# A change to a kernel

A Trainium2 kernel in raw Bass. Each change is traced through the code before it is run; then its result is given, and at the end why.

## The inputs

From the reference program:

~~~python
D_MODEL = 1024
BATCH = 1
SEQ = 1024
DEPTH = 1
CHUNK = 64
Q_BLOCK = 128
D_PLE = 256
D_MIX = D_MODEL
RET_WIDTH = D_MIX // 2
RET_HEADS = 4
RET_HEAD_DIM = RET_WIDTH // RET_HEADS
MLA_HEADS = 4
MLA_NOPE_DIM = 128
MLA_ROPE_DIM = 64
MLA_V_DIM = (D_MIX - RET_WIDTH) // MLA_HEADS
MLA_QK_DIM = MLA_NOPE_DIM + MLA_ROPE_DIM
Q_LORA = 256
KV_LORA = 128
D_FF = -(-8 * D_MODEL // (3 * 256)) * 256
ROPE_BASE = 10000.0
RMS_EPS = 1e-6
GN_EPS = 1e-5
IN_SIZES = (RET_WIDTH, RET_WIDTH, RET_WIDTH, RET_WIDTH, Q_LORA, KV_LORA, MLA_ROPE_DIM)
IN_COLS = sum(IN_SIZES)
IN_SPLITS = tuple(int(v) for v in np.cumsum(IN_SIZES)[:-1])
kernel_name = "hybrid_retention_mla_block"
_drawn_inputs = setup_inputs
def setup_inputs(seed: int = 0) -> dict:
    key = jax.random.key(seed)
    ks = jax.random.split(key, 20)
    f32 = jnp.float32
    def w(k, shape, fan_in):
        return jax.random.normal(k, shape, f32) * (fan_in ** -0.5)
    def gain(k, shape):
        return 1.0 + 0.02 * jax.random.normal(k, shape, f32)
    start = jax.random.randint(ks[2], (BATCH, 1), 0, 4096, dtype=jnp.int32)
    positions = (start + jnp.arange(SEQ, dtype=jnp.int32)[None, :]).astype(jnp.int32)
    return {
        "x": jax.random.normal(ks[0], (BATCH, SEQ, D_MODEL), f32),
        "p": jax.random.normal(ks[1], (DEPTH, BATCH, SEQ, D_PLE), f32),
        "positions": positions,
        "mix_norm_g": gain(ks[3], (DEPTH, D_MODEL)),
        "w_in": w(ks[4], (DEPTH, D_MODEL, IN_COLS), D_MODEL),
        "q_norm_g": gain(ks[5], (DEPTH, Q_LORA)),
        "w_uq": w(ks[6], (DEPTH, Q_LORA, MLA_HEADS * MLA_QK_DIM), Q_LORA),
        "kv_norm_g": gain(ks[7], (DEPTH, KV_LORA)),
        "w_ukv": w(ks[8], (DEPTH, KV_LORA, MLA_HEADS * (MLA_NOPE_DIM + MLA_V_DIM)), KV_LORA),
        "w_o": w(ks[9], (DEPTH, D_MIX, D_MODEL), D_MIX),
        "ffn_norm_g": gain(ks[10], (DEPTH, D_MODEL)),
        "w_ffn_gate": w(ks[11], (DEPTH, D_MODEL, D_FF), D_MODEL),
        "w_ffn_up": w(ks[12], (DEPTH, D_MODEL, D_FF), D_MODEL),
        "w_ffn_down": w(ks[13], (DEPTH, D_FF, D_MODEL), D_FF),
        "ple_norm_g": gain(ks[14], (DEPTH, D_MODEL)),
        "w_ple_gate": w(ks[15], (DEPTH, D_MODEL, D_MODEL), D_MODEL),
        "w_ple_proj": w(ks[16], (DEPTH, D_PLE, D_MODEL), D_PLE),
        "final_norm_g": gain(ks[17], (D_MODEL,)),
    }
def setup_inputs(seed=0):
    import zlib
    import numpy as np
    out = dict(_drawn_inputs(seed))
    spreads = {}
    factors = {'mix_norm_g': 3.549,
     'q_norm_g': 8.0,
     'kv_norm_g': 8.0,
     'ffn_norm_g': 4.538,
     'ple_norm_g': 8.0,
     'final_norm_g': 2.872}
    for name, (base, spread) in spreads.items():
        noise = np.random.default_rng([zlib.crc32(name.encode()), seed]).standard_normal(out[name].shape)
        drawn = base * np.exp(spread * noise) if base else spread * noise
        out[name] = __import__('jax').numpy.asarray(drawn.astype(out[name].dtype))
    for name, factor in factors.items():
        out[name] = (out[name] * factor).astype(out[name].dtype)
    return out
~~~

## The kernel

This version passes the check below. Parts that the changes do not touch are left out, as marked.

~~~python
from contextlib import ExitStack
import numpy as np
import concourse.bass as bass
from concourse import mybir
F32 = mybir.dt.float32
F32R = mybir.dt.float32r
I32 = mybir.dt.int32
U16 = mybir.dt.uint16
ALU = mybir.AluOpType
ACT = mybir.ActivationFunctionType
AXX = mybir.AxisListType.X
P = 128
S = 1024
D = 1024
T = S // P
# ... lines 16 to 57 left out
def build(nc, t_in, out):
    ctx = ExitStack()
    with ctx:
        def sb(name, shape, dt=F32):
            return ctx.enter_context(nc.sbuf_tensor(name, shape, dt))
        def sem(name):
            return ctx.enter_context(nc.semaphore(name))
        X = sb("X", [P, T * D])
# ... lines 66 to 72 left out
        GB = sb("GB", [P, D])
# ... lines 74 to 77 left out
        PIH = sb("PIH", [P, 1])
        GNE = sb("GNE", [P, 1])
        ST = sb("ST", [P, 128])
        GK = sb("GK", [P, 3 * K])
        PS = ctx.enter_context(nc.psum_tensor("PS", [P, 8, HALF], F32))
        ident = CST[:, C_IDENT:C_IDENT + P]
        X3 = X[:, :].rearrange("p (t n) -> p t n", t=T)
# ... lines 85 to 90 left out
        def tmp(a, n):
            return TMP[:, a:a + n]
        def bank(b, n=HALF):
            return PS[:, b, 0:n]
# ... lines 95 to 110 left out
        s_warm, w_even_hi, w_even_lo = sem("s_warm"), sem("w_even_hi"), sem("w_even_lo")
        s_x = [sem(f"s_x{i}") for i in range(4)]
# ... lines 113 to 121 left out
        def raw(m):
            return RAW[:, (m % 4) * 1024:(m % 4) * 1024 + 1024]
# ... lines 124 to 127 left out
        def split_hi(e, m, dst, src, more=0):
            arrived(e, m, more * 4)
            nc.scalar.copy(dst, src).then_inc(w_hi, 1)
        def split_lo(e, m, dst, hi, src, more=0):
# ... lines 132 to 143 left out
        def mixed_hi(gains, g, c, src, n=HALF):
# ... lines 145 to 148 left out
        def mixed_lo(gains, g, c, src, n=HALF):
# ... lines 150 to 154 left out
        def product(dst, tile, slot, n=HALF, before=None):
            tok = slice(tile * P, tile * P + P)
            for k in range(K):
                if before:
                    before(k)
                w_h, w_l = big(slot, 0, k, n), big(slot, 1, k, n)
                nc.tensor.matmul(dst, HTH[:, k, tok], w_h, start=(k == 0), stop=False)
                nc.tensor.matmul(dst, HTH[:, k, tok], w_l, start=False, stop=False)
                last = nc.tensor.matmul(dst, HTL[:, k, tok], w_h, start=False, stop=(k == K - 1))
            return last
# ... lines 165 to 186 left out
        def turned_hi(e, s, t):
            e.wait_ge(s.turned, t + 1)
            for j in range(2):
                src = bank(2 * (t % 2) + j).rearrange("p (k n) -> p k n", k=4)
                nc.scalar.copy(HTH[:, 4 * j:4 * j + 4, t * P:t * P + P], src).then_inc(s.hi, 1)
        def turned_lo(e, s, t):
            for j in range(2):
                e.wait_ge(s.hi, 2 * t + j + 1)
                src = bank(2 * (t % 2) + j).rearrange("p (k n) -> p k n", k=4)
# ... lines 196 to 247 left out
        def pool_setup(e):
            nc.gpsimd.memset(IDLE, 0.0).then_inc(s_setup, 1)
            nc.gpsimd.memset(NEGH[:, :], -0.5).then_inc(s_setup, 1)
            nc.gpsimd.memset(PIH[:, :], float(np.pi / 2)).then_inc(s_setup, 1)
            nc.gpsimd.memset(GNE[:, :], GN_EPS).then_inc(s_setup, 1)
            e.wait_ge(s_setup, 4)
        def pool_1(e):
            pool_setup(e)
            def latent_rstd(t):
# ... lines 257 to 262 left out
                nc.gpsimd.tensor_tensor(c, ST[:, 16 + 2 * t:18 + 2 * t], NEGH[:, 0:2], ALU.pow).then_inc(lat_rstd, 1)
# ... lines 264 to 268 left out
        def act_1(e):
            def squares(t):
                e.wait_ge(s_x[t % 4], 16 * (t // 4 + 1))
# ... lines 272 to 274 left out
            def high(t, k=0, n=K):
                e.wait_ge(s_e[t % 4], 16 * (t // 4 + 1))
                d = slice(t * P, t * P + P)
                nc.scalar.copy(HTH[:, k:k + n, d], rows_turned(t)[:, k:k + n]).then_inc(n_mix.hi, n // 4)
# ... lines 279 to 286 left out
            nc.scalar.activation(ST[:, 120:121], PIH[:, 0:1], ACT.Square).then_inc(s_warm, 1)
# ... lines 288 to 310 left out
        def latent_squares(e, t):
# ... lines 312 to 317 left out
            nc.scalar.activation(SINK_Q, b[:, 0:QL], ACT.Square, scale=r, accum_out=ST[:, 16 + 2 * t:17 + 2 * t]).then_inc(ckv_out, 1)
            nc.scalar.activation(SINK_KV, b[:, QL:QL + KVL], ACT.Square, scale=r,
                                 accum_out=ST[:, 17 + 2 * t:18 + 2 * t]).then_inc(ckv_out, 1)
# ... lines 321 to 343 left out
        def tables_act(e):
# ... lines 345 to 348 left out
            nc.scalar.activation(COS, turns, ACT.Sin, bias=PIH[:, 0:1], scale=-1.0).then_inc(s_sin, 1)
# ... lines 350 to 409 left out
        def pe_1(e):
# ... lines 411 to 416 left out
            for t in range(T):
                e.wait_ge(n_mix.lo, 2 * t + 2 if t else 1)
                product(bank(LAT_AT[t], MLA_IN), t, 1, MLA_IN, first if t == 0 else None).then_inc(lat_done, 1)
        z_proj, z_out = sem("z_proj"), sem("z_out")
# ... lines 421 to 430 left out
        NR = HEADS * T
# ... lines 432 to 459 left out
        def latents_turn(e, t):
# ... lines 461 to 465 left out
            if t in W_QK_AT:
                e.wait_ge(a_w_lo, W_QK_AT.index(t) + 1)
# ... lines 468 to 470 left out
        def latents_hi(e, t):
            if t == 0:
                e.wait_ge(z_proj, NR - T)
# ... lines 474 to 492 left out
        def latent_values(e, t):
            free, count = ((z_out, 2 * NR), (qk_out, NR))[t] if t < 2 else (b_v_out, t - 1)
# ... lines 495 to 497 left out
        def rotary_turn(e, t):
            free, count = ((r_probs, NR), (gn_rows, NR - 1), (r_state, states_before(NR)), (gn_rows, NR),
                           (b_qr, 1), (b_qr, 4), (b_ab, 14), (b_ab, 16))[t]
            e.wait_ge(b_qs, t + 1)
            e.wait_ge(free, count)
            for h in range(HEADS):
                last = nc.tensor.transpose(PS[:, TURN_BANK[t], h * P:h * P + P], QS[t % 2][:, h * P:h * P + P], ident)
            last.then_inc(b_turn, 1)
# ... lines 506 to 521 left out
        def rotary_high(e, t, engine):
# ... lines 523 to 525 left out
            elif t == 1:
# ... lines 527 to 536 left out
        def value_rows(e, t):
            e.wait_ge(b_v, t + 1)
            nc.scalar.copy(VALL[:, t], bank(VALUE_BANK[t])).then_inc(b_v_out, 1)
        def rotary_rows(e, t):
            e.wait_ge(b_turn, t + 1)
            nc.scalar.copy(QRA[:, :, t * P:t * P + P],
                           bank(TURN_BANK[t]).rearrange("p (h n) -> p h n", h=HEADS)).then_inc(b_qr, 1)
        def pe_2(e):
            e.wait_ge(s_ident, 16)
# ... lines 546 to 559 stand in the diff
                u = s - 1
                if 0 <= u < NR:
                    e.wait_ge(rot, 3 * u + 2)
                    if u:
                        e.wait_ge(qk_out, u)
                    nc.tensor.transpose(PS[:, B_T, 0:P], Z(u)[:, 0:P], ident)
                    nc.tensor.transpose(PS[:, B_T, P:2 * P], Z(u)[:, P:2 * P], ident).then_inc(qk_turned, 1)
# ... lines 567 to 597 left out
            rotary_turn(e, 0)
        def act_2(e):
            for s in range(NR + 1):
                if s - NR + T in W_QK_AT:
                    query_weights_hi(e, W_QK_AT.index(s - NR + T))
                if s < NR:
                    e.wait_ge(z_proj, s + 1)
# ... lines 605 to 607 left out
                    b = PS[:, 4 + s % 2]
# ... lines 609 to 614 left out
                if 0 <= u < NR:
# ... lines 616 to 619 left out
                    nc.scalar.copy(QKT[u % 2], bank(B_T, 2 * P)).then_inc(qk_out, 1)
                if s < NR - T and s % 2 == 0:
                    head, c = s // T, s % T // 2
                    if head:
                        e.wait_ge(z_proj, head * T)
                    arrived(e, M_RET + 4 + 4 * head + c)
                    e.wait_ge(s_rawb[c], 16 * (head + 2))
                    mixed_hi(GK, (head + 1) % 2, c, raw(c))
# ... lines 628 to 661 left out
        def dve_2(e):
            e.wait_ge(s_sin, 2)
            e.wait_ge(s_const, 16 * 5)
            for s in range(NR + 3):
                if s - NR + T in W_QK_AT:
                    query_weights_lo(e, W_QK_AT.index(s - NR + T))
# ... lines 668 to 698 left out
                if 0 <= u < NR:
                    e.wait_ge(r_okv, u + 1)
                    nc.vector.bn_stats(ST[:, 68:74], bank(B_O[u % 2], P)).then_inc(gn_stats, 1)
# ... lines 702 to 708 left out
                    elif carried(u):
                        nc.vector.tensor_copy(STATE, bank(B_KV, P)).then_inc(r_state, 1)
                    nc.vector.bn_aggr(ST[:, 64:66], ST[:, 68:74]).then_inc(gn_stats, 1)
# ... lines 712 to 716 left out
                    nc.vector.tensor_scalar(ON[u % 2], bank(B_O[u % 2], P), ST[:, 64:65], ST[:, 66:67],
                                            ALU.subtract, ALU.mult).then_inc(gn_rows, 1)
                if s < NR - T and s % 2 == 0:
                    head, c = s // T, s % T // 2
                    if head:
                        e.wait_ge(z_proj, head * T)
                    e.wait_ge(w_hi, M_RET + 4 + 4 * head + c + 1)
                    mixed_lo(GK, (head + 1) % 2, c, raw(c))
# ... lines 725 to 727 left out
        b_w, b_w_lo, b_v, b_v_out = sem("b_w"), sem("b_w_lo"), sem("b_v"), sem("b_v_out")
        b_q, b_ab, b_rot, b_qs, b_turn, b_qr = (sem("b_q"), sem("b_ab"), sem("b_rot"), sem("b_qs"),
                                                sem("b_turn"), sem("b_qr"))
        q_w, a_w, a_w_lo = sem("q_w"), sem("a_w"), sem("a_w_lo")
        b_qh, o_w_hi, o_w_lo = sem("b_qh"), sem("o_w_hi"), sem("o_w_lo")
        a_proj, a_hi, a_lo = sem("a_proj"), sem("a_hi"), sem("a_lo")
        a_scores, a_max, a_bias = sem("a_scores"), sem("a_max"), sem("a_bias")
# ... lines 735 to 740 stand in the diff
        WQ = [WF[:, WS + p * 1024:WS + p * 1024 + 1024].rearrange("p (h k n) -> p h k n", h=HEADS, k=2) for p in range(2)]
        WR = [WF[:, WS + 2048 + p * 1024:WS + 2560 + p * 1024].rearrange("p (k n) -> p k n", k=2) for p in range(2)]
        WV = [WF[:, WS + 2560 + p * 1024:WS + 3072 + p * 1024] for p in range(2)]
# ... lines 744 to 749 left out
        PT = [tmp(2048, 1024), tmp(3072, 1024)]
        VH = GB[:, :].rearrange("p (t n) -> p t n", t=T)
# ... lines 752 to 776 left out
        W_QK_AT = (3, 5)
        def query_weights(e, pair):
            if pair == 0:
                e.wait_ge(s_att, 64)
            e.wait_ge(lat_lo, W_QK_AT[pair])
            for i in range(2):
                for k in range(2):
                    last = nc.tensor.matmul(W_QK_BANK[:, i, k], RAWU[:, 2 * pair + i, k], RAWK[:, 2 * pair + i],
                                            start=True, stop=True)
            last.then_inc(q_w, 1)
        def query_weights_hi(e, pair):
            e.wait_ge(q_w, pair + 1)
            nc.scalar.copy(WQ[0][:, 2 * pair:2 * pair + 2], W_QK_BANK).then_inc(a_w, 1)
# ... lines 790 to 793 left out
        def latent_weights_hi(e, t):
            if t == 2:
                e.wait_ge(s_att, 64)
                nc.scalar.copy(WR[0], RAWR).then_inc(b_w, 1)
            if t == 4:
                nc.scalar.copy(WV[0], RAWV).then_inc(b_w, 1)
# ... lines 800 to 806 left out
        def act_3a(e):
            for t in range(2, T):
                if t < T - 1:
# ... lines 810 to 822 stand in the diff
        def dve_3a(e):
            for t in range(4, T - 1):
                rotary_products(e, t)
                rotary_low(e, t - 2)
# ... lines 827 to 838 stand in the diff
        def pe_3a(e):
            for t in range(4, T):
                latent_queries(e, t)
                latent_values(e, t)
                if t == T - 1:
                    e.wait_ge(b_qr, 2)
# ... lines 845 to 863 stand in the diff
            three(query_bank(h, b), [([WQ[x][:, h, k] for x in range(2)], [CT[y][:, k, blk] for y in range(2)])
                                     for k in range(2)]).then_inc(a_proj, 1)
        def queries_hi(e, h, b):
            e.wait_ge(a_proj, h * 2 + b + 1)
            blk = slice(b * HALF, (b + 1) * HALF)
            nc.scalar.copy(QT[h % 2][0][:, blk], query_bank(h, b)).then_inc(a_hi, 1)
        def queries_lo(e, h, b):
            e.wait_ge(a_hi, h * 2 + b + 1)
            blk = slice(b * HALF, (b + 1) * HALF)
            nc.vector.tensor_tensor(QT[h % 2][1][:, blk], query_bank(h, b), QT[h % 2][0][:, blk].bitcast(F32),
                                    ALU.subtract).then_inc(a_lo, 1)
# ... lines 875 to 877 left out
        def score_banks(t):
            nb, n = seen(t)
            return PS[:, SCORE_BANK[t]:SCORE_BANK[t] + nb, 0:n]
        def value_part(h, j):
            return VH[:, j] if h == HEADS - 1 else VALL[:, j, h * HD:(h + 1) * HD]
# ... lines 883 to 892 stand in the diff
            tok = slice(t * P, t * P + P)
            q_h, q_l = QT[h % 2]
            nb, width = seen(t)
            for c in range(nb):
                blk = slice(c * width, c * width + max(width, 2 * P))
                dst = bank(SCORE_BANK[t] + c, max(width, 2 * P))
                for i, (a, b) in enumerate(((q_h, KT[0]), (q_h, KT[1]), (q_l, KT[0]), (QRA[:, h], KR[0]), (QRA[:, h], KR[1]))):
                    last = nc.tensor.matmul(dst, a[:, tok], b[:, blk], start=(i == 0), stop=(i == 4))
            last.then_inc(a_scores, 1)
        def pe_turn(e, n):
            t = n % T
            e.wait_ge(a_prob, 2 * n + 2)
            e.wait_ge(a_pt, n)
            if n == 0:
# ... lines 907 to 912 stand in the diff
            if n == (HEADS - 1) * T:
# ... lines 914 to 930 stand in the diff
                    if h * T + m < NR:
                        pe_scores(e, h * T + m)
# ... lines 933 to 948 left out
        def out_weights_hi(e, h, i):
            e.wait_ge(s_att, h * 32 + 96)
            a = h * 1024 + 8192 + i * HALF
            nc.scalar.copy(WF[:, a:a + HALF], RAWO[:, i * HALF:(i + 1) * HALF]).then_inc(o_w_hi, 1)
# ... lines 953 to 957 left out
        def act_exp(e, n):
            t = n % T
            e.wait_ge(a_bias, n + 1)
            if n >= 2:
                e.wait_ge(a_turn, n - 1)
            nb, width = seen(t)
            dst = tmp((t % 2) * 1024, nb * width).rearrange("p (b n) -> p b n", b=nb)
            nc.scalar.activation(dst, score_banks(t), ACT.Exp, bias=ST[:, 76 + t % 2:77 + t % 2],
                                 scale=SCALE, accum_out=ST[:, 78 + t % 2:79 + t % 2]).then_inc(a_exp, 1)
        def act_out_hi(e, n):
            h, t = n // T, n % T
            e.wait_ge(a_pv, n + 1)
            nc.scalar.copy(HTH[:, h + 4, t * P:t * P + P], bank(6 + t % 2, P)).then_inc(a_o_hi, 1)
        def act_3b(e):
            e.wait_ge(r_done, NR)
            act_exp(e, 0)
            for n in range(NR):
# ... lines 975 to 983 left out
                    act_out_hi(e, n - 1)
                if last_head and t == T - 2:
# ... lines 986 to 997 stand in the diff
        def dve_biggest(e, n):
            t = n % T
            e.wait_ge(a_scores, n + 1)
            if n >= 2:
                e.wait_ge(a_exp, n - 1)
            src = score_banks(t)
            nb, width = seen(t)
            nc.vector.memset(src[0:CHUNK, nb - 1, width - CHUNK:width], MASKED).then_inc(a_max, 1)
            e.wait_ge(a_max, 2 * n + 1)
            nc.vector.tensor_reduce(ST[:, 74 + t % 2:75 + t % 2], src, mybir.AxisListType.XY if nb > 1 else AXX,
                                    ALU.max).then_inc(a_max, 1)
            e.wait_ge(a_max, 2 * n + 2)
            nc.vector.tensor_scalar(ST[:, 76 + t % 2:77 + t % 2], ST[:, 74 + t % 2:75 + t % 2], -SCALE, None,
# ... lines 1011 to 1017 left out
        def dve_divide(e, n):
            t = n % T
            e.wait_ge(a_exp, n + 1)
            nc.vector.reciprocal(ST[:, 80 + t % 2:81 + t % 2], ST[:, 78 + t % 2:79 + t % 2]).then_inc(a_prob, 1)
            e.wait_ge(a_prob, 2 * n + 1)
            p = tmp((t % 2) * 1024, (t + 1) * P)
            nc.vector.tensor_scalar(p, p, ST[:, 80 + t % 2:81 + t % 2], None, ALU.mult).then_inc(a_prob, 1)
        def dve_3b(e):
# ... lines 1026 to 1028 left out
            for n in range(NR):
# ... lines 1030 to 1035 left out
                if t in (0, 2) and not last_head:
                    queries_lo(e, h + 1, t // 2)
# ... lines 1038 to 1046 left out
        def pool_3b(e):
            e.wait_ge(b_v_out, T)
# ... lines 1049 to 1053 left out
        def pe_retention_turn(e, tiles):
            for t in tiles:
                if t >= 4:
                    e.wait_ge(rt_lo, t - 3)
                for k in range(4):
                    last = nc.tensor.transpose(PS[:, (t + 2) % 4, k * P:k * P + P], RET[:, t, k * P:k * P + P], ident)
                last.then_inc(rt_turned, 1)
        def act_retention_hi(e, tiles):
            for t in tiles:
                e.wait_ge(rt_turned, t + 1)
                nc.scalar.copy(HTH[:, 0:4, t * P:t * P + P],
# ... lines 1065 to 1083 left out
        d_hi, d_lo, f_down, f_added = sem("d_hi"), sem("d_lo"), sem("f_down"), sem("f_added")
# ... lines 1085 to 1128 left out
        def z_part(which, y, k, n=P):
# ... lines 1130 to 1141 left out
        def sp_4(e):
# ... lines 1143 to 1147 left out
            for t in range(4, T):
                e.dma_start(X3[:, t, :], t_in["x"][t * P:(t + 1) * P, :]).then_inc(s_x[t % 4], 16)
# ... lines 1150 to 1152 left out
            for t in range(4):
                e.dma_start(X3[:, t, :], t_in["x"][t * P:(t + 1) * P, :]).then_inc(s_x[t], 16)
            e.wait_ge(a_pv, NR)
            e.dma_start(GB[:, :], t_in["ffn_norm_g"].partition_broadcast(P)).then_inc(s_gain, 16)
# ... lines 1157 to 1167 left out
        def out_product(e, n):
# ... lines 1169 to 1174 left out
            if n == 1:
                e.wait_ge(a_pt, NR)
# ... lines 1177 to 1180 left out
            product(out_bank(n), t, 1 - half).then_inc(o_done, 1)
# ... lines 1182 to 1224 left out
        def ffn_squares(e, i):
# ... lines 1226 to 1229 left out
            nc.scalar.activation(HTH[:, :, t * P:t * P + P], X3[:, t, :].rearrange("p (k n) -> p k n", k=K), ACT.Square,
                                 accum_out=ST[:, 48 + i:49 + i]).then_inc(n_ffn.squares, 1)
        def rows_x(e, s, i, t, col):
            norm_rows(e, s, i, col, X3[:, t, :], tmp(2048 + (i % 2) * 1024, 1024))
        def add_x(e, src, t, lo, n, done):
            x = X3[:, t, lo:lo + n]
            nc.vector.tensor_tensor(x, x, src, ALU.add).then_inc(done, 1)
        def act_4(e):
            def b_hi(i):
# ... lines 1239 to 1241 left out
                if i % 2 == 0:
                    nc.scalar.copy(pair_cols("B11", 0, p), as_k(bank(0))).then_inc(f_b_hi, 1)
                    nc.scalar.copy(pair_cols("B21", 0, p), as_k(bank(1))).then_inc(f_b_hi, 1)
                    return
                if p < 3:
                    e.wait_ge(f_t_lo, 2 * p)
                    nc.scalar.copy(T_RAW3, bank(2)).then_inc(f_r12, 1)
                    nc.scalar.copy(pair_cols("B22", 0, p), as_k(bank(3))).then_inc(f_b_hi, 1)
                    nc.scalar.copy(pair_cols("B12", 0, p), as_k(bank(2))).then_inc(f_b_hi, 1)
                else:
                    nc.scalar.copy(pair_cols("B12", 0, p), as_k(bank(2))).then_inc(f_b_hi, 1)
                    nc.scalar.copy(pair_cols("B22", 0, p), as_k(bank(3))).then_inc(f_b_hi, 1)
                    e.wait_ge(f_t_lo, 2 * p)
                    e.wait_ge(f_b_lo, 4 * p + 3)
                    nc.scalar.copy(T_RAW3, bank(2)).then_inc(f_r12, 1)
            def t_hi(p):
                for n, name in ((2, "T2"), (4, "T3")):
                    e.wait_ge(f_t, 4 * p + n)
                    nc.scalar.copy(pair_cols(name, 0, p), as_k(t_raw(name, p))).then_inc(f_t_hi, 1)
# ... lines 1261 to 1265 left out
            for which in range(2):
                nc.scalar.copy(z_part(which, 0, 0, 1024), raw_gu(0, 1024 * which, 1024)).then_inc(f_w_hi, 3 + which)
# ... lines 1268 to 1283 left out
            for p in range(4):
                e.wait_ge(f_t, 4 * p + 1)
                e.wait_ge(f_prod, 3)
                nc.scalar.copy(pair_cols("T1", 0, p), as_k(t_raw("T1", p))).then_inc(f_t_hi, 1)
# ... lines 1288 to 1290 left out
            for p in range(4):
                e.wait_ge(f_prod, 7)
                nc.scalar.copy(pair_cols("T4", 0, p), as_k(t_raw("T4", p))).then_inc(f_t_hi, 1)
# ... lines 1294 to 1651 left out
        CHUNKS = 5
        STEPS = 7 * CHUNKS
# ... lines 1654 to 1704 left out
        def sp_moving(e, c, which):
            w = t_in["w_ffn_down"]
            for g in which:
                if c and g == 0:
                    e.wait_ge(r_t, 4 * c - 2)
                    e.wait_ge(d_lo, 7 * c - 4)
                if c and g == 1:
                    e.wait_ge(r_t, 4 * c)
                if c and g == 2:
                    e.wait_ge(d_lo, 7 * c - 1)
                if c and g == 3:
                    e.wait_ge(r_t, 4 * c - 1)
                    e.wait_ge(d_lo, 7 * c - 2)
                if c < CHUNKS:
                    odd, late = g % 2, g // 2
                    rows = w[c * 4 * P:(c + 1) * 4 * P].rearrange("(a b p) n -> b p a n", a=2, b=2)
                    e.dma_start(as_2(raw(g)), rows[odd, :, :, late * HALF:(late + 1) * HALF]).then_inc(s_raw[g], 16)
                elif g < 2:
                    e.wait_ge(s_rows, 48 * (PAIRS - 1) + 64)
                    ops = HID[1:3, PAIRS - 1] if g else HID[0:4:3, PAIRS - 1]
                    e.dma_start(as_2(raw(g)), ops.rearrange("o p n -> p o n")).then_inc(s_raw[g], 16)
                else:
                    r = NB - 2 + g - 2
                    e.dma_start(raw(g), w[r * P:(r + 1) * P, :]).then_inc(s_raw[g], 16)
        def moving_arrived(e, c, g):
            e.wait_ge(s_raw[g], RAW_BASE + 16 * (c + 1))
        def moving_sum(e, c, n):
            if n == 0:
                moving_arrived(e, c, 0)
                moving_arrived(e, c, 2)
                e.wait_ge(d_lo, 7 * c + 1)
                nc.gpsimd.tensor_tensor(raw(0), raw(2), raw(0), ALU.subtract).then_inc(r_t, 1)
            if n == 1:
                if c == 0:
                    e.wait_ge(s_row_sums, 64 * (PAIRS - 1))
                else:
                    e.wait_ge(d_lo, 7 * c)
                moving_arrived(e, c, 3)
                e.wait_ge(r_t, 4 * c + 1)
                nc.gpsimd.tensor_tensor(T_BUF, raw(3), raw(0), ALU.subtract).then_inc(r_t, 1)
            if n == 2:
                e.wait_ge(r_t, 4 * c + 1)
                nc.gpsimd.tensor_tensor(raw(2), raw(3), raw(2), ALU.subtract).then_inc(r_t, 1)
            if n == 3:
                moving_arrived(e, c, 1)
                e.wait_ge(d_lo, 7 * c + 4)
                e.wait_ge(r_t, 4 * c + 2)
                nc.gpsimd.tensor_tensor(T_BUF, raw(1), T_BUF, ALU.subtract).then_inc(r_t, 1)
        def ring_hi(e, u):
            c, q = u // 7, u % 7
            before = used_by(u)
            if before is None:
                e.wait_ge(f_prod, upto(NB - 1, FREED[u]))
            else:
                e.wait_ge(f_down, 4 * before + 4)
# ... lines 1760 to 1764 left out
            nc.scalar.copy(ring(u, 1, 0), as_2(moving_raw(u))).then_inc(d_hi, 1)
            done, count = rows_arrived(u)
            e.wait_ge(done, count)
            nc.scalar.copy(ring(u, 0, 0), as_2(rows_raw(u))).then_inc(d_hi, 1)
        def ring_lo(e, u):
            e.wait_ge(d_hi, 2 * u + 1)
            nc.vector.tensor_tensor(ring(u, 1, 1), as_2(moving_raw(u)), ring(u, 1, 0).bitcast(F32),
                                    ALU.subtract).then_inc(d_lo, 1)
# ... lines 1773 to 1776 left out
        def pe_step(e, s):
            q = s % 7
            e.wait_ge(d_lo, s + 1)
            e.wait_ge(r_alo, s + 1)
            before = same_banks(s)
            for p in range(4):
                if before >= 0:
                    e.wait_ge(f_added, 4 * before + p + 1)
# ... lines 1785 to 1809 left out
        def down_part(n, y, a=0, width=1024):
            c = 8192 + 2048 * n + 1024 * y + a
            return WF[:, c:c + width]
        def down_hi(e, n):
            moving_arrived(e, CHUNKS, n)
            e.wait_ge(f_down, 4 * (26 if n < 2 else 28) + 4)
            nc.scalar.copy(down_part(n, 0), raw(n)).then_inc(d_hi, 1)
        def down_lo(e, n):
            e.wait_ge(d_hi, 2 * STEPS + LAST_ORDER.index(n) + 1)
            nc.vector.tensor_tensor(down_part(n, 1), raw(n), down_part(n, 0).bitcast(F32),
                                    ALU.subtract).then_inc(d_lo, 1)
        def pe_down(e):
            e.wait_ge(d_lo, STEPS + 4)
# ... lines 1823 to 1837 left out
        def pe_5(e):
            for j in range(1, NB):
                pe_block(e, j)
            for s in range(STEPS):
                pe_step(e, s)
            pe_down(e)
        def act_5(e):
            for j in range(1, NB):
                act_block(e, j)
            for u in range(2, STEPS):
# ... lines 1848 to 1856 left out
        def dve_5(e):
# ... lines 1858 to 1861 left out
            for s in range(STEPS):
                add_step(e, s, 0)
                add_step(e, s, 1)
                if s + 3 < STEPS:
                    ring_lo(e, s + 3)
                elif s < STEPS - 1:
                    down_lo(e, LAST_ORDER[s + 3 - STEPS])
                add_step(e, s, 2)
                add_step(e, s, 3)
                if s == STEPS - 2:
                    down_lo(e, LAST_ORDER[2])
                    down_lo(e, LAST_ORDER[3])
# ... lines 1874 to 1882 stand in the diff
        LAST_SUM = ST[:, 84:85]
        GATE_AT = ((0, 4096), (12288, 0))
        SIG = [JUNK[:, 0:HALF], JUNK[:, HALF:2 * HALF]]
# ... lines 1886 to 1890 left out
        def piece_raw(z):
            return GB[:, :] if z < 6 else raw(z)
        def piece_hi(e, z):
# ... lines 1894 to 1902 left out
            if z < 6:
                nc.scalar.copy(WF[:, a:a + 1024], piece_raw(z)).then_inc(e_hi, 1)
# ... lines 1905 to 1926 left out
        def sp_piece(e, z):
            if z < 2:
                e.wait_ge(e_lo if z else r_alo, 1)
                e.dma_start(piece_raw(z), t_in["w_ple_proj"][z * P:(z + 1) * P, :]).then_inc(s_e[z % 4], 16)
                return
            if z < 6:
                e.wait_ge(e_lo, z)
            else:
                e.wait_ge(d_lo, STEPS + 4)
            half, c = (z - 2) // 4, (z - 2) % 4
            w = t_in["w_ple_gate"].rearrange("(k p) n -> p k n", p=P)
            e.dma_start(piece_raw(z).rearrange("p (k n) -> p k n", k=2),
                        w[:, 2 * c:2 * c + 2, half * HALF:(half + 1) * HALF]).then_inc(s_e[z % 4], 16)
        def sp_6(e):
# ... lines 1941 to 1950 stand in the diff
                e.wait_ge(n_out.normed, t + 1)
                e.dma_start(out[t * P:(t + 1) * P, :], raw(t)).then_inc(s_out[t % 4], 16)
# ... lines 1953 to 1959 stand in the diff
            if t:
                e.wait_ge(n_ple.squares, t)
# ... lines 1962 to 1987 stand in the diff
            e.wait_ge(x_joined, t + 1)
            for j in range(2):
                nc.scalar.copy(HTH[:, 4 * j:4 * j + 4, t * P:t * P + P], joined(j)).then_inc(n_ple.hi, 1)
        def joined_lo(e, t):
            d = slice(t * P, t * P + P)
            for j in range(2):
                e.wait_ge(n_ple.hi, 2 * t + j + 1)
                nc.vector.tensor_tensor(HTL[:, 4 * j:4 * j + 4, d], joined(j), HTH[:, 4 * j:4 * j + 4, d].bitcast(F32),
                                        ALU.subtract).then_inc(n_ple.lo, 1)
# ... lines 1997 to 2000 left out
        def act_6(e):
            def p_high(t):
# ... lines 2003 to 2005 left out
                nc.scalar.copy(p_part(t, 0), p_rows(t)).then_inc(p_hi, 1)
            def sigmoid(u):
# ... lines 2008 to 2011 left out
                    e.wait_ge(g_added, u - 1)
                nc.scalar.activation(SIG[u % 2], bank(4 + 2 * (u % 2)), ACT.Sigmoid,
# ... lines 2014 to 2025 stand in the diff
                if t >= 2:
                    squares_half(e, 0, t - 2)
# ... lines 2028 to 2041 left out
            for i in range(2):
# ... lines 2043 to 2045 left out
                nc.scalar.activation(SINK[:, 0:n], X3[:, T - 1, HALF + i * n:HALF + i * n + n], ACT.Square, scale=D ** -0.5,
                                     accum_out=LAST_SUM if i else ST[:, 112 + T - 1:112 + T]).then_inc(n_out.squares, 1)
            e.wait_ge(n_out.rstd, 2 * T + 2)
            e.wait_ge(g_last, 2)
            nc.scalar.activation(raw(T - 1)[:, HALF:D], raw(T - 1)[:, HALF:D], ACT.Copy,
                                 scale=rstd_of(96, T - 1)).then_inc(g_last, 1)
            e.wait_ge(g_last, 3)
            e.dma_start(out[(T - 1) * P:T * P, HALF:D], raw(T - 1)[:, HALF:D]).then_inc(s_out[3], 16)
        def squares_half(e, half, t):
# ... lines 2055 to 2059 left out
            nc.scalar.activation(SINK[:, 0:HALF], X3[:, t, half * HALF:(half + 1) * HALF], ACT.Square, scale=D ** -0.5,
                                 accum_out=ST[:, 96 + 16 * half + t:97 + 16 * half + t]).then_inc(n_out.squares, 1)
        def dve_6(e):
# ... lines 2063 to 2066 left out
            def gated(u):
# ... lines 2068 to 2071 left out
                x = X3[:, u % T, (u // T) * HALF:(u // T) * HALF + HALF]
                nc.vector.tensor_tensor(x, x, SIG[u % 2], ALU.add).then_inc(g_added, 1)
            def gated_last(i):
                n = HALF // 2
                sig = SIG[1][:, i * n:i * n + n]
                x = X3[:, T - 1, HALF + i * n:HALF + i * n + n]
# ... lines 2078 to 2080 left out
                nc.vector.tensor_tensor(sig, sig, bank(4 if i else 7, n), ALU.mult).then_inc(g_mul, 1)
                e.wait_ge(g_mul, 2 * T + i)
                nc.vector.tensor_tensor(x, x, sig, ALU.add).then_inc(g_added, 1)
# ... lines 2084 to 2095 stand in the diff
                if t == 6:
                    piece_lo(e, 6)
                    piece_lo(e, 7)
# ... lines 2099 to 2110 left out
            e.wait_ge(g_last, 1)
            nc.vector.tensor_scalar(raw(T - 1)[:, 0:HALF], raw(T - 1)[:, 0:HALF], rstd_of(96, T - 1), None,
                                    ALU.mult).then_inc(n_out.normed, 1)
# ... lines 2114 to 2120 stand in the diff
            if t == 0:
# ... lines 2122 to 2137 stand in the diff
            for t in range(T):
                c = ST[:, 96 + t:97 + t]
                e.wait_ge(n_out.squares, T + t + 1)
                nc.gpsimd.tensor_tensor(c, c, ST[:, 112 + t:113 + t], ALU.add).then_inc(n_out.rstd, 1)
# ... lines 2142 to 2262 left out
~~~

## The check

Each version is built for the chip and then run in the instruction-level simulator with its race detector on. The run must end, and the outputs must be finite and agree with the reference within bounds. A version can fail by a data race, a semaphore race, a deadlock, NaN or inf, wrong values, a read of memory that it has not written, or a refusal by the build. The simulator fills memory that was never written with NaN and refuses most reads of bytes that still belong to an earlier tile.

## Change 1, to the kernel above

~~~diff
--- before.py
+++ after.py
@@ -546,14 +546,16 @@
             for s in range(NR + 3):
                 if s < 5:
                     e.wait_ge(lat_rows, 3 * (1, 3, 4, 6, 7)[s])
-                if s - NR + T in W_QK_AT:
-                    query_weights(e, W_QK_AT.index(s - NR + T))
                 if s < NR:
                     if s % T == 0:
                         e.wait_ge(w_lo, M_RET + 4 * (s // T + 1))
                     if s >= 2:
                         e.wait_ge(z_out, 2 * (s - 1))
-                    product(bank(4 + s % 2), s % T, s // T % 2).then_inc(z_proj, 1)
+                    def amid(k):
+                        if k == 4:
+                            query_weights(e, W_QK_AT.index(s - NR + T))
+                    product(bank(4 + s % 2), s % T, s // T % 2,
+                            before=amid if s - NR + T in W_QK_AT else None).then_inc(z_proj, 1)
                 elif s == NR:
                     latent_queries(e, 0)
                     latent_values(e, 0)
@@ -735,6 +737,7 @@
         a_exp, a_prob, a_turn = sem("a_exp"), sem("a_prob"), sem("a_turn")
         a_pt, a_pv, a_o_hi, a_o_lo = sem("a_pt"), sem("a_pv"), sem("a_o_hi"), sem("a_o_lo")
         a_vh = sem("a_vh")
+        a_turn_left, a_pt_left = sem("a_turn_left"), sem("a_pt_left")
         rt_turned, rt_hi, rt_lo = sem("rt_turned"), sem("rt_hi"), sem("rt_lo")
         CT = [WF[:, 0:4096].rearrange("p (k n) -> p k n", k=4), WF[:, 4096:8192].rearrange("p (k n) -> p k n", k=4)]
         WS = 16384
@@ -810,13 +813,12 @@
                     rotary_high(e, t - 2, nc.scalar.copy)
                 if t >= 4:
                     rotary_rows(e, t - 4)
-                if t == T - 1:
-                    nc.scalar.activation(ST[:, 120:121], PIH[:, 0:1], ACT.Exp).then_inc(s_warm, 1)
                 value_rows(e, t)
                 if t == T - 1:
                     queries_hi(e, 0, 0)
             rotary_rows(e, T - 4)
             rotary_rows(e, T - 3)
+            nc.scalar.activation(ST[:, 120:121], PIH[:, 0:1], ACT.Exp).then_inc(s_warm, 1)
             queries_hi(e, 0, 1)
             rotary_rows(e, T - 2)
             rotary_rows(e, T - 1)
@@ -827,12 +829,12 @@
             rotary_high(e, T - 3, nc.vector.tensor_copy)
             rotary_low(e, T - 3)
             rotary_products(e, T - 1)
-            queries_lo(e, 0, 0)
             rotary_high(e, T - 2, nc.vector.tensor_copy)
             rotary_low(e, T - 2)
-            queries_lo(e, 0, 1)
+            queries_lo(e, 0, 0)
             rotary_high(e, T - 1, nc.vector.tensor_copy)
             rotary_low(e, T - 1)
+            queries_lo(e, 0, 1)
         def pool_3a(e):
             for t in range(4, T):
                 rotary_sums(e, t)
@@ -845,19 +847,17 @@
                     head_queries(e, 0, 0)
                 rotary_turn(e, t - 3)
             rotary_turn(e, T - 3)
-            e.wait_ge(b_qr, 3)
+            e.wait_ge(b_v_out, T - 1)
             head_queries(e, 0, 1)
             rotary_turn(e, T - 2)
-            rotary_turn(e, T - 1)
         def query_bank(h, b):
-            return bank(5 if h else 2 + b)
+            return bank(5 if h or b else 2)
         def head_queries(e, h, b):
             if h == 0:
                 e.wait_ge(a_w_lo, 2)
             elif b == 0:
                 e.wait_ge(a_pt, (h - 1) * T)
-                if h >= 2:
-                    e.wait_ge(a_scores, (h - 1) * T)
+                e.wait_ge(a_lo, h * 2)
             else:
                 e.wait_ge(a_lo, h * 2 + 1)
             blk = slice(b * HALF, (b + 1) * HALF)
@@ -883,10 +883,10 @@
         def pe_scores(e, n):
             h, t = n // T, n % T
             if h == 0:
-                e.wait_ge(b_qr, (1, 2, 3, 5, 5, 6, 7, 8)[t])
+                e.wait_ge(b_qr, (1, 3, 3, 5, 5, 6, 7, 8)[t])
             if n == 2:
                 e.wait_ge(b_v_out, T)
-            if t == 0 or t == 4 or n == 1:
+            if t in (0, 4):
                 e.wait_ge(a_lo, h * 2 + (1 if t == 0 else 2))
             if n >= 4:
                 e.wait_ge(a_exp, n - 2 if t in (2, 3, 4) else n - 1 if t != 1 else n - 2)
@@ -907,6 +907,8 @@
                 e.wait_ge(b_qr, 7)
             for j in range(t + 1):
                 last = nc.tensor.transpose(PS[:, 4 + j // 4, (j % 4) * P:(j % 4) * P + P], tmp((t % 2) * 1024 + j * P, P), ident)
+                if j == 3 and t >= 4:
+                    last.then_inc(a_turn_left, 1)
             last.then_inc(a_turn, 1)
         def pe_values(e, n):
             h, t = n // T, n % T
@@ -914,17 +916,24 @@
                 e.wait_ge(a_vh, 1)
             if n < 2:
                 e.wait_ge(b_qr, 7 + n)
-            e.wait_ge(a_pt, n + 1)
+            if t >= 4:
+                e.wait_ge(a_pt_left, 4 * h + t - 3)
+            else:
+                e.wait_ge(a_pt, n + 1)
             if n >= 2:
                 e.wait_ge(a_o_lo, n - 1)
             for j in range(t + 1):
+                if j == 4:
+                    e.wait_ge(a_pt, n + 1)
                 last = nc.tensor.matmul(bank(6 + t % 2, P), value_part(h, j), PT[t % 2][:, j * P:j * P + P], start=(j == 0),
                                         stop=(j == t))
             last.then_inc(a_pv, 1)
         AHEAD = ((3,), (4,), (), (5,), (6,), (7,), (8, 9), (10,))
         def pe_3b(e):
-            for n in range(3):
-                pe_scores(e, n)
+            pe_scores(e, 0)
+            pe_scores(e, 1)
+            rotary_turn(e, T - 1)
+            pe_scores(e, 2)
             for n in range(NR):
                 h, t = n // T, n % T
                 for m in AHEAD[t]:
@@ -986,12 +995,18 @@
                     act_retention_hi(e, [0])
                 if t in (4, 5):
                     out_weights_hi(e, h, t - 4)
-                e.wait_ge(a_turn, n + 1)
                 if n >= 2:
                     e.wait_ge(a_pv, n - 1)
-                width = (t + 1) * P
-                src = PS[:, 4:6, :].rearrange("p b n -> p (b n)")[:, 0:width]
-                nc.scalar.copy(PT[t % 2][:, 0:width], src).then_inc(a_pt, 1)
+                left = min(t + 1, 4) * P
+                right = (t + 1) * P - left
+                if right:
+                    e.wait_ge(a_turn_left, 4 * h + t - 3)
+                    nc.scalar.copy(PT[t % 2][:, 0:left], bank(4)).then_inc(a_pt_left, 1)
+                    e.wait_ge(a_turn, n + 1)
+                    nc.scalar.copy(PT[t % 2][:, left:left + right], bank(5, right)).then_inc(a_pt, 1)
+                else:
+                    e.wait_ge(a_turn, n + 1)
+                    nc.scalar.copy(PT[t % 2][:, 0:left], bank(4, left)).then_inc(a_pt, 1)
             act_retention_hi(e, (2, 3))
             act_out_hi(e, NR - 1)
             act_retention_hi(e, range(4, T))
@@ -1874,9 +1889,10 @@
         s_p, p_hi, p_lo = sem("s_p"), sem("p_hi"), sem("p_lo")
         e_hi, e_lo, g_kh, e_scaled = sem("e_hi"), sem("e_lo"), sem("g_kh"), sem("e_scaled")
         g_last = sem("g_last")
-        x_halves, x_turned, x_joined = sem("x_halves"), sem("x_turned"), sem("x_joined")
+        x_halves, x_joined = sem("x_halves"), sem("x_joined")
+        x_turned = [sem("x_turned0"), sem("x_turned1")]
         g_gate, g_done, g_sig, g_mul, g_added = sem("g_gate"), sem("g_done"), sem("g_sig"), sem("g_mul"), sem("g_added")
-        s_out = [sem(f"s_out{i}") for i in range(4)]
+        s_out, ROWS_IN = s_x, 16 * 4
         PW = 16384
         PIN = tmp(0, 2048).rearrange("p (k n) -> p k n", k=2)
         PTP = [WF[:, c:c + 2048].rearrange("p (k n) -> p k n", k=2) for c in (8192, 10240)]
@@ -1941,10 +1957,14 @@
             e.wait_ge(r_alo, STEPS)
             e.wait_ge(d_lo, STEPS)
             e.dma_start(PIN, t_in["p_turned"].rearrange("(k p) n -> p k n", p=P)).then_inc(s_p, 16)
-            for z in range(6, 10):
-                sp_piece(e, z)
+            sp_piece(e, 6)
+            sp_piece(e, 7)
             for t in range(T):
                 sp_x_turn(e, t)
+            e.wait_ge(x_turned[1], 16 * T // 2)
+            sp_piece(e, 8)
+            e.wait_ge(x_joined, T)
+            sp_piece(e, 9)
             e.wait_ge(n_ple.lo, 2 * T)
             e.dma_start(GB[:, :], t_in["final_norm_g"].partition_broadcast(P)).then_inc(s_gain, 16)
             for t in range(T - 1):
@@ -1953,7 +1973,7 @@
             e.wait_ge(n_out.normed, T)
             e.dma_start(out[(T - 1) * P:T * P, 0:HALF], raw(T - 1)[:, 0:HALF]).then_inc(s_out[3], 16)
             for c in range(4):
-                e.wait_ge(s_out[c], 16 * T // 4 + (16 if c == 3 else 0))
+                e.wait_ge(s_out[c], ROWS_IN + 16 * T // 4 + (16 if c == 3 else 0))
         SINK = PS[:, 0:2, :].rearrange("p b n -> p (b n)")
         def ple_squares(e, t):
             e.wait_ge(f_added, N_DOWN + 2 * t + 2)
@@ -1962,26 +1982,30 @@
             norm_squares(e, n_ple, t, 48, X3[:, t, :], SINK)
         def words_of(x):
             return x.bitcast(U16).rearrange("p (n b) -> p b n", b=2)
-        HALVES, HALVES_T, JOINED = tmp(2048, 1024).bitcast(U16), tmp(3072, 1024).bitcast(U16), GB[:, :]
+        HALVES = [tmp(2048, 1024).bitcast(U16), raw(0).bitcast(U16)]
+        HALVES_T = [tmp(3072, 1024).bitcast(U16), raw(1).bitcast(U16)]
+        JOINED = GB[:, :]
         def x_split(e, t):
             if t == 0:
                 e.wait_ge(r_alo, STEPS)
+            elif t == 1:
+                e.wait_ge(d_lo, STEPS + 4)
             else:
-                e.wait_ge(x_turned, 16 * t)
+                e.wait_ge(x_turned[t % 2], 16 * (t // 2))
             e.wait_ge(f_added, N_DOWN + 2 * t + 2)
-            nc.gpsimd.tensor_copy(HALVES.rearrange("p (b n) -> p b n", b=2), words_of(X3[:, t, :])).then_inc(x_halves, 1)
+            nc.gpsimd.tensor_copy(HALVES[t % 2].rearrange("p (b n) -> p b n", b=2), words_of(X3[:, t, :])).then_inc(x_halves, 1)
         def sp_x_turn(e, t):
             e.wait_ge(x_halves, t + 1)
-            if t:
-                e.wait_ge(x_joined, t)
-            e.dma_start_transpose(HALVES_T.rearrange("p (c n) -> p c n", n=P), HALVES).then_inc(x_turned, 16)
+            if t >= 2:
+                e.wait_ge(x_joined, t - 1)
+            e.dma_start_transpose(HALVES_T[t % 2].rearrange("p (c n) -> p c n", n=P), HALVES[t % 2]).then_inc(x_turned[t % 2], 16)
         def x_join(e, t):
-            e.wait_ge(x_turned, 16 * t + 16)
+            e.wait_ge(x_turned[t % 2], 16 * (t // 2 + 1))
             if t:
                 e.wait_ge(n_ple.lo, 2 * t)
             else:
                 e.wait_ge(e_lo, 6)
-            nc.gpsimd.tensor_copy(words_of(JOINED), HALVES_T.rearrange("p (b n) -> p b n", b=2)).then_inc(x_joined, 1)
+            nc.gpsimd.tensor_copy(words_of(JOINED), HALVES_T[t % 2].rearrange("p (b n) -> p b n", b=2)).then_inc(x_joined, 1)
         def joined(j):
             return JOINED[:, j * HALF:(j + 1) * HALF].rearrange("p (k n) -> p k n", k=4)
         def joined_hi(e, t):
@@ -2014,12 +2038,11 @@
                                      scale=rstd_of(48, u % T)).then_inc(g_sig, 1)
             for t in range(T):
                 ple_squares(e, t)
-                if t in (5, 7):
-                    joined_hi(e, (t - 5) // 2)
-            joined_hi(e, 2)
+                if t in (4, 6):
+                    joined_hi(e, t // 2 - 2)
             for t in range(T):
                 p_high(t)
-                if 1 <= t <= 5:
+                if t <= 5:
                     joined_hi(e, t + 2)
                 if t >= 1:
                     sigmoid(t - 1)
@@ -2084,12 +2107,11 @@
             for t in range(T):
                 add_down(e, 2 * t)
                 add_down(e, 2 * t + 1)
-                if t in (5, 7):
-                    joined_lo(e, (t - 5) // 2)
-            joined_lo(e, 2)
+                if t in (4, 6):
+                    joined_lo(e, t // 2 - 2)
             for t in range(T):
                 p_low(t)
-                if 1 <= t <= 5:
+                if t <= 5:
                     joined_lo(e, t + 2)
                 if t >= 1:
                     gated(t - 1)
@@ -2114,7 +2136,7 @@
         def last_half(e, half):
             cols = slice(half * HALF, (half + 1) * HALF)
             if half == 0:
-                e.wait_ge(s_out[3], 16)
+                e.wait_ge(s_out[3], ROWS_IN + 16)
             e.wait_ge(g_added, 2 * T + 1 if half else 2 * T - 1)
             nc.vector.tensor_tensor(raw(T - 1)[:, cols], X3[:, T - 1, cols], GB[:, cols], ALU.mult).then_inc(g_last, 1)
         def out_rows(e, t):
@@ -2122,16 +2144,16 @@
                 e.wait_ge(s_gain, 32)
                 e.wait_ge(e_lo, 10)
             if t >= 4:
-                e.wait_ge(s_out[t % 4], 16)
+                e.wait_ge(s_out[t % 4], ROWS_IN + 16)
             e.wait_ge(n_out.rstd, 2 * t + 3)
             norm_rows(e, n_out, t, 96, X3[:, t, :], raw(t))
         def pool_6(e):
             x_split(e, 0)
             for t in range(T):
+                if t < T - 1:
+                    x_split(e, t + 1)
                 norm_rstd(e, n_ple, t, 48)
                 x_join(e, t)
-                if t < T - 1:
-                    x_split(e, t + 1)
             e.wait_ge(n_out.squares, T)
             nc.gpsimd.tensor_scalar(ST[:, 96:104], ST[:, 96:104], EPS, None, ALU.add).then_inc(n_out.rstd, 1)
             e.wait_ge(n_out.rstd, 1)
~~~

### Trace

1. Hunks in order.
- `pe_2`: `query_weights` moves from before `product` to its `k == 4` callback, at s = 27 and 29 (`W_QK_AT = (3, 5)`, NR - T = 24).
- New semaphores `a_turn_left`, `a_pt_left`.
- `act_3a`: the Exp warm-up goes after `rotary_rows(T - 3)`.
- `dve_3a`: both `queries_lo` move one place later.
- `pe_3a`: `head_queries(0,1)` waits `b_v_out` 7 and uses bank 5 instead of 3. `rotary_turn(T-1)` leaves.
- `head_queries`: b == 0 waits `a_lo` 2h; the `a_scores` wait goes.
- `pe_scores`: the table gives 3 for t = 1; n == 1 loses its `a_lo` wait.
- `pe_turn`, `pe_values`, `act_3b`: banks 4 and 5 handed over separately.
- `pe_3b`: `rotary_turn(7)` goes between scores 1 and 2.
- Stage 6: `s_out` is `s_x` offset by 64; HALVES, HALVES_T and `x_turned` become two deep, using raw(0) and raw(1); pieces 8 and 9 load later; `joined` and `x_split` orders change.

2. Can PE block in the callback? At s = 27 it has passed `z_out` 52, then needs `lat_lo` 3. Act and DVE enter iteration 27 with `query_weights_hi/lo`, so they wait for `q_w` 1 first. `z_out` 52 covers products 0 to 25, finished in iterations up to 25. `lat_lo` 3 is the low parts of tiles 0 to 2, the same need the old position had, with the DVE stopped at the same place. No cycle. At s = 29 the numbers are 56 and 5, with the same shape.

3. Does the start=True inside an open accumulation hurt? By the Trainium skill's PSUM page, `first_mm` clears bits of its own 2 KiB bank only. The open group is in bank 5 (s odd). W_QK_BANK's number is left out. At s = 27 the old position wrote it right before product 27 went into bank 5, with no wait between them for Act's and DVE's reads of it, so a passing kernel did not have it in bank 5. `latents_turn` waits `a_w_lo` before its later use, and still follows the product. `w_h, w_l` are fetched after `before(k)` and the closure's `s` is current. Clean.

4. Bank 5 for queries (0,1): who held it? z products used 4 and 5. Value tile t waits `b_v_out` t-1 for t >= 2, so values alternate between two banks: the even one freed by `z_out` 64 (the last z product, s = 31, is in bank 5), the odd one freed by `qk_out` 32 (B_T). `b_v_out` 7 means value rows 0 to 6 have been read, which matches bank 5 being the even bank. The tables VALUE_BANK and TURN_BANK are left out. Turns 3 and 5 are freed by `gn_rows` and `b_qr` 4, hence a retention bank and not a z bank.

5. Who writes bank 5 next? `head_queries(1,0)`: it now waits `a_lo` 2, so both Act (through `a_hi`) and DVE have read it. `pe_turn(4)` writes it too, and `pe_scores(4)`, issued at n = 1 through AHEAD, waits `a_lo` 2. `pe_turn(0)` only writes bank 4. For h = 2, `a_lo` 4 is head 1's two halves. Closed.

6. Is the removed `a_scores` wait needed for QT[h % 2]? For h = 2, PE waits `a_pt` 8. Copy 7 needs `a_turn` 8, which needs `a_prob` 16, then `a_exp` 8, then `a_scores` 8. All head 0 scores are done before `a_proj`, so QT[0] is free for Act.

7. Score 1 without `a_lo` 2: its tokens 128 to 255 are in query half 0, covered by score 0's `a_lo` 1. The old extra wait fitted query bank 3. The old `b_qr` 3 before bank 3's query is now carried by the table entry 3, so turn 2's read of bank 3 still comes first.

8. Does moving `rotary_turn(7)` deadlock? Score 0 needs `b_qr` 1 and `a_lo` 1. Act's `queries_hi(0,0)` precedes rows 4 and 5; DVE's `queries_lo(0,0)` follows `rotary_low(6)`, which needs at most QS[0] after turn 4. Turn 4 comes after `head_queries(0,0)` on PE and does not wait for `a_lo`. Turn 5 needs `b_qs` 6 and `b_qr` 4, and turn 6 `b_qs` 7, all earlier. Turn 7 needs `b_qs` 8 from `rotary_low(7)`, ahead of `queries_lo(0,1)`. Act ends on `rotary_rows(7)`, waiting `b_turn` 8; scores 0 and 1 need nothing after it. Value 1 waits `b_qr` 8. No cycle.

9. Split turn. t = 4, h = 0: the transpose j = 3 increments `a_turn_left` to 1, j = 4 increments `a_turn`. They are different instructions because t >= 4. Act waits 4h + t - 3 = 1, copies 512 columns of bank 4, then waits `a_turn` 5 and copies 128 of bank 5. t = 7, h = 3: count 16, right 512. `pe_values` waits `a_pt_left`, then `a_pt` at j == 4. PE writes bank 5 while Act reads bank 4, so there is no shared bank. PT reuse keeps `a_pv` n-1 ahead of both copies. `pe_turn(5)` rewrites bank 4 on `a_pt` 5, the right copy, behind the left copy; the Trainium skill calls ScalarE's queue strict FIFO. Closed.

10. Semaphore reuse: `s_x[i]` gets two loads in stage 1 (waits reach 32) and two in `sp_4`, hence 64 = ROWS_IN. Output row 3 takes `s_x[3]` to 80, which `last_half` awaits. The final value is 64 + 16 + 32 = 112, equal to 64 + 32 + 16. Channels 0 to 2 end at 96. Rows t >= 4 wait 80. Loads are long done before an output can start.

11. raw(0) and raw(1): `x_split(1)` waits `d_lo` STEPS+4, so all four final groups have been read by Act and DVE. Transpose 1 writes raw(1) only after `x_halves` 2. The pair (HALVES[1], HALVES_T[1]) is 2048 U16 each, 4 KiB, matching 1024 fp32. Piece 8 is raw(0): it waits `x_turned[1]` 64, the four odd transposes. Piece 9 is raw(1): it waits `x_joined` 8. Pieces 6 and 7 are slots 2 and 3, untouched.

12. Two-deep trips. Split 2 waits `x_turned[0]` 16; transpose 2 waits `x_joined` 1; join 2 waits `x_turned[0]` 32. Transpose 2 is issued only after join 0 saw 16, so two increments of one semaphore are never in flight. Split 7 waits `x_turned[1]` 48, transpose 7 waits `x_joined` 6, join 7 waits 64. Transposes all issue from SP, one stream, so the DMA page's corruption warning about two streams does not apply.

13. Stage 6 cycle? Pool runs split 0, 1, join 0, split 2, join 1. DVE blocks on `joined_lo(0)` after tile 4's adds; join 0 needs only tiles 0 and 1. `joined_lo(1)` follows tile 6; join 1 needs split 2 and `n_ple.lo` 2. The second loops take 2 to 7 at t = 0 to 5, once each on Act and DVE. DVE's pieces 6 and 7 come at t == 6, so the later pieces 8 and 9 are wanted after every join. HTH is written one tile earlier than before. The final down product's parts are `down_part` in WF, and tile 0 of HTH is written after tile 4's sums. The lines of `pe_down` are mostly left out, but nothing printed makes it read HTH.

14. No fault found. The riskiest new access is the query product in bank 5, with its producer-side free `b_v_out` 7 and its reader-side close in `e.wait_ge(a_lo, h * 2)` and score 4's `a_lo` 2. The remaining doubt is the unseen bank tables. The forecast is that the version passes.

Verdict before the run: it passes the check (chance of passing: 84 in 100).

### Result

The version passed the check. It also gave the right result on a Trainium2 chip.

## Why change 1 passed

A near version failed with a semaphore race:

~~~text
SemaphoreRace: Pool (I-1764) waits for semaphore $247 x_turned >= 16, which can be met by SP (I-577) (incremented it to 16) and also by SP (I-579) (incremented it to 32): on hardware the wait may pass after either.
~~~

From that version to this one:

~~~diff
--- before.py
+++ after.py
@@ -1890,5 +1890,6 @@
         e_hi, e_lo, g_kh, e_scaled = sem("e_hi"), sem("e_lo"), sem("g_kh"), sem("e_scaled")
         g_last = sem("g_last")
-        x_halves, x_turned, x_joined = sem("x_halves"), sem("x_turned"), sem("x_joined")
+        x_halves, x_joined = sem("x_halves"), sem("x_joined")
+        x_turned = [sem("x_turned0"), sem("x_turned1")]
         g_gate, g_done, g_sig, g_mul, g_added = sem("g_gate"), sem("g_done"), sem("g_sig"), sem("g_mul"), sem("g_added")
         s_out, ROWS_IN = s_x, 16 * 4
@@ -1961,5 +1962,5 @@
             for t in range(T):
                 sp_x_turn(e, t)
-            e.wait_ge(x_turned, 16 * T)
+            e.wait_ge(x_turned[1], 16 * T // 2)
             sp_piece(e, 8)
             e.wait_ge(x_joined, T)
@@ -1991,5 +1992,5 @@
                 e.wait_ge(d_lo, STEPS + 4)
             else:
-                e.wait_ge(x_turned, 16 * (t - 1))
+                e.wait_ge(x_turned[t % 2], 16 * (t // 2))
             e.wait_ge(f_added, N_DOWN + 2 * t + 2)
             nc.gpsimd.tensor_copy(HALVES[t % 2].rearrange("p (b n) -> p b n", b=2), words_of(X3[:, t, :])).then_inc(x_halves, 1)
@@ -1998,7 +1999,7 @@
             if t >= 2:
                 e.wait_ge(x_joined, t - 1)
-            e.dma_start_transpose(HALVES_T[t % 2].rearrange("p (c n) -> p c n", n=P), HALVES[t % 2]).then_inc(x_turned, 16)
+            e.dma_start_transpose(HALVES_T[t % 2].rearrange("p (c n) -> p c n", n=P), HALVES[t % 2]).then_inc(x_turned[t % 2], 16)
         def x_join(e, t):
-            e.wait_ge(x_turned, 16 * t + 16)
+            e.wait_ge(x_turned[t % 2], 16 * (t // 2 + 1))
             if t:
                 e.wait_ge(n_ple.lo, 2 * t)
~~~

The likeliest place to break was the change from one transpose in flight to two. `sp_x_turn` waits on `x_joined` only `if t >= 2`, so transposes 0 and 1 can overlap. In the near version both raised one `x_turned`. The message says that a Pool wait for 16 can be met by SP I-577 or by I-579. Two Pool waits there have that value, `x_join(0)` and `x_split(2)`; the message does not say which one I-1764 is.

Here each parity has its own semaphore: `.then_inc(x_turned[t % 2], 16)`. Within one parity, transpose t waits `x_joined` t - 1, so join t - 2 is done. That join waited for the full count of transpose t - 2. So increments of one semaphore never overlap. The kernel before the change used one semaphore safely, since transpose t waited `x_joined` t.

The rule comes from the message and from the Trainium skill's DMA page: two DMAs in flight on one semaphore can fill each other's count, so where a wait counts only one of them, each in-flight slot needs its own. All the transposes issue from SP, so that page's warning about two transposing streams does not apply. The near version on a chip: not run.

The trace in hindsight. The forecast was right. Step 12 decided it, with the counts 16, 32, 48 and 64 and the order between transposes 0 and 2. Step 13 is false in "HTH is written one tile earlier than before": only joined tiles 0 and 1 move, from after tiles 5 and 7 to after 4 and 6. Tile 2 now follows `p_high(0)` and `p_low(0)`, and tiles 3 to 7 keep their place. Steps 3, 4 and 7 rest on tables or lines left out (`W_QK_BANK`, `VALUE_BANK`, `TURN_BANK`, `SCORE_BANK`, the place of `latents_turn`), and step 13 on `pe_down`. The pass settles their doubts about races and values in the simulator, and the chip gave the right result.

To carry over. When a chain of DMAs goes from one buffer to two, check whether two DMAs can now be in flight on one semaphore while a wait counts only one of them; if so, give each buffer its own, and recount every wait on it.
